# A change to a kernel

A Trainium2 kernel in raw Bass. Each change is traced through the code before it is run; then its result is given, and at the end why.

## The inputs

From the reference program:

~~~python
D_MODEL = 1024
BATCH = 1
SEQ = 512
DEPTH = 1
D_MIX = D_MODEL
POOL_WIDTH = D_MIX // 4
POOL_WINDOWS = (2, 4, 8, 16)
POOL_GROUP = POOL_WIDTH // len(POOL_WINDOWS)
ATT_WIDTH = D_MIX - POOL_WIDTH
HEAD_DIM = 64
N_ATT_HEADS = ATT_WIDTH // HEAD_DIM
DILATED_GROUPS = ((128, 1), (512, 4), (2048, 16))
ATT_BLOCK = 128
N_BUCKETS = 32
MAX_DISTANCE = 2048
N_EXPERTS = 32
TOP_K = 4
D_FF = D_MODEL
SWIGLU_LIMIT = 7.0
SWIGLU_ALPHA = 1.702
MOE_BLOCK = 128
RMS_EPS = 1e-5
NEG_INF = -1e30
kernel_name = 'hybrid_pool_dilated_attn_moe'
_drawn_inputs = setup_inputs
def setup_inputs(seed: int = 0) -> dict:
    key = jax.random.key(seed)
    ks = jax.random.split(key, 16)
    f32 = jnp.float32
    n_in = POOL_WIDTH + 3 * ATT_WIDTH
    nrm = lambda k, shape, scale: jax.random.normal(k, shape, f32) * scale
    return {
        'x': jax.random.normal(ks[0], (BATCH, SEQ, D_MODEL), f32),
        'norm1_g': 1.0 + nrm(ks[1], (DEPTH, D_MODEL), 0.05),
        'w_in': nrm(ks[2], (DEPTH, D_MODEL, n_in), D_MODEL ** -0.5),
        'pool_w': nrm(ks[3], (DEPTH, len(POOL_WINDOWS), POOL_GROUP, POOL_GROUP), POOL_GROUP ** -0.5),
        'pool_scale': 1.0 + nrm(ks[4], (DEPTH, POOL_WIDTH), 0.1),
        'rel_bias': nrm(ks[5], (N_BUCKETS, N_ATT_HEADS), 0.5),
        'w_out': nrm(ks[6], (DEPTH, D_MIX, D_MODEL), D_MIX ** -0.5),
        'norm2_g': 1.0 + nrm(ks[7], (DEPTH, D_MODEL), 0.05),
        'router_w': nrm(ks[8], (DEPTH, D_MODEL, N_EXPERTS), D_MODEL ** -0.5),
        'router_b': nrm(ks[9], (DEPTH, N_EXPERTS), 0.01),
        'w_gate_up': nrm(ks[10], (DEPTH, N_EXPERTS, D_MODEL, 2 * D_FF), D_MODEL ** -0.5),
        'b_gate_up': nrm(ks[11], (DEPTH, N_EXPERTS, 2 * D_FF), 0.02),
        'w_down': nrm(ks[12], (DEPTH, N_EXPERTS, D_FF, D_MODEL), D_FF ** -0.5),
        'b_down': nrm(ks[13], (DEPTH, N_EXPERTS, D_MODEL), 0.02),
        'final_g': 1.0 + nrm(ks[14], (D_MODEL,), 0.05),
    }
def setup_inputs(seed=0):
    import zlib
    import numpy as np
    out = dict(_drawn_inputs(seed))
    spreads = {}
    factors = {'b_gate_up': 5.538, 'b_down': 6.299}
    for name, (base, spread) in spreads.items():
        noise = np.random.default_rng([zlib.crc32(name.encode()), seed]).standard_normal(out[name].shape)
        drawn = base * np.exp(spread * noise) if base else spread * noise
        out[name] = __import__('jax').numpy.asarray(drawn.astype(out[name].dtype))
    for name, factor in factors.items():
        out[name] = (out[name] * factor).astype(out[name].dtype)
    return out
~~~

## The kernel

This version passes the check below. Parts that the changes do not touch are left out, as marked.

~~~python
import math
from contextlib import ExitStack
import concourse.bass as bass
import numpy as np
from concourse import mybir
F32 = mybir.dt.float32
F16 = mybir.dt.float16
I32 = mybir.dt.int32
U32 = mybir.dt.uint32
ALU = mybir.AluOpType
ACT = mybir.ActivationFunctionType
AX = mybir.AxisListType
P = 128
D = 1024
S = 512
TT = S // P
KT = D // P
POOL_W = 256
WINDOWS = (2, 4, 8, 16)
PG = POOL_W // 4
HEADS = 12
DH = 64
PAIRS = HEADS // 2
ATT_W = HEADS * DH
BUCKETS = 32
MAX_DIST = 2048
BRANCHES = ((128, 1), (512, 4), (2048, 16))
E = 32
TOPK = 4
FF = 1024
EPS = 1e-5
LIMIT = 7.0
ALPHA = 1.702
MASKED = -1e30
CH = 32
NCH = 3
JT = NCH * CH
BLOCKS = -(-S // JT)
LISTS = NCH + 1
PAIR = NCH
Q = D // 4
UNIT = 2048
RING = 18
MIX_RING = 12
MIXR = KT * S + 64
WORK = 12288
IN_UNITS = 10
OUT_UNITS = 4
PRE = IN_UNITS + OUT_UNITS
V_UNITS = 3
V_GROUPS = 2 * TT
GROUPS = V_GROUPS + 2 * (IN_UNITS - V_UNITS)
JOB_UNITS = 12
FREED = JOB_UNITS - 2
EARLY = 4
LEAST = 2
AHEAD = NCH - 1
HALF = 6
SOON = 2
JOBS_MAX = 56
COUNT_MAX = 2 + NCH * JOBS_MAX
FAR = 4096
SKIP = 16384
RLEN = 640
C_ID, C_TRI, C_ONE = 0, 128, 256
C_IOTA = 384
C_TOK = 416
C_CNT = 432
C_INVW = 464
C_SKIPJ = 466
C_PART = 467
C_TOK4 = 468
C_FIRST = 472
C_AFTER = 473
C_BEFORE = C_AFTER + 56
C_LIMITS = C_BEFORE + 56
C_EVEN = C_LIMITS + 5
C_SKIPG = C_EVEN + 32
C_LATER = C_SKIPG + 1
C_SLOT = C_LATER + E
C_END = C_SLOT + JT
ROWS = 5
BSPLIT = 4
BPIECE = 5 * Q // BSPLIT
BSTEP = CH // BSPLIT
def bucket_of(dist):
    exact = BUCKETS // 2
    nf = np.maximum(dist, 1).astype(np.float32)
    large = exact + (np.log(nf / np.float32(exact)) / np.float32(math.log(MAX_DIST / exact))
                     * np.float32(BUCKETS - exact)).astype(np.int32)
    return np.where(dist < exact, dist, np.minimum(large, BUCKETS - 1))
# ... lines 92 to 126 left out
def tri(i):
    return i * (i + 1) // 2
def program(nc, x, w_in, w_out, norm1, norm2, final_g, rel_bias, pool_w, pool_scale, router_w,
# ... lines 130 to 132 left out
    bias_by_dist = nc.dram_tensor("bias_by_dist", [HEADS, RLEN], F32).ap()
    h2_rows = nc.dram_tensor("h2_rows", [S * 4, Q], F32).ap()
    y_rows = nc.dram_tensor("y_rows", [S * TOPK * 4, Q], F32).ap()
    with ExitStack() as ctx:
        def sb(name, shape, dt=F32):
            return ctx.enter_context(nc.sbuf_tensor(name, shape, dt))
        def sem(name):
            return ctx.enter_context(nc.semaphore(name))
        def psum(name, banks):
            return ctx.enter_context(nc.psum_tensor(name, [P, 512 * banks], F32))
        bank01, bank2, bank3, bank4, bank56, bank7 = (psum("bank01", 2), psum("bank2", 1), psum("bank3", 1),
                                                      psum("bank4", 1), psum("bank56", 2), psum("bank7", 1))
        bank = [bank01[:, 0:512], bank01[:, 512:1024], bank2, bank3, bank4, bank56[:, 0:512], bank56[:, 512:1024], bank7]
        tail = {2: bank01, 3: bank56}
        arena = sb("arena", [P, MIX_RING * UNIT + MIXR + WORK])
        ring = arena[:, 0:RING * UNIT].rearrange("p (s n) -> p s n", s=RING)
# ... lines 149 to 153 left out
        cst = sb("cst", [P, C_END])
# ... lines 155 to 162 left out
        ident = cst[:, C_ID:C_ID + P]
# ... lines 164 to 204 left out
        before = work[:, o + 1248:o + 1280]
# ... lines 206 to 220 left out
        def ranked(k, t):
            return ring[:, 2 * k + t // 2, (t % 2) * D:(t % 2 + 1) * D]
        def final_rank(t):
            return ring[:, 6 + t // 2, (t % 2) * D:(t % 2 + 1) * D]
        def tail_diag(t, k):
            a = ((t - 2) * (TOPK - 1) + k - 1) * P
            return ring[:, MIX_RING + 1, a:a + P]
        def final_sum(t):
            return tail[t][:, :] if t in tail else xs[:, t, :]
        def final_out(t):
            return ring[:, 8 + t // 2, (t % 2) * D:(t % 2 + 1) * D]
# ... lines 232 to 238 left out
        xT = hT[:, 2:4, :].rearrange("p a (c n) -> p (a c) n", c=2)
# ... lines 240 to 244 left out
        two_full = [sem(f"two_full{u}") for u in range(0, JOB_UNITS, 2)]
# ... lines 246 to 273 left out
        op_done = sem("op_done")
# ... lines 275 to 281 left out
        first_done, x_first = sem("first_done"), sem("x_first")
        out_used = sem("out_used")
        x2_done = sem("x2_done")
# ... lines 285 to 311 left out
        def logit_bank(t):
            return bank[6][:, t * E:(t + 1) * E] if t < TT - 1 else bank[7][:, 0:E]
        def part_bank(t):
            return bank[7][:, P:2 * P] if t < TT - 1 else bank[1][:, 2 * P:3 * P]
        def mix_slot(n):
            return (n + MIX_RING - IN_UNITS + KT) % MIX_RING
        block = ctx.enter_context(nc.Block())
        @block.sync
        def _(sp):
            def groups_before(n):
                return V_GROUPS + 2 * max(n - V_UNITS, 0)
            def load_x(t):
                sp.dma_start(xs[:, t, :], xv[t]).then_inc(x_in[t], 16)
            load_x(0)
            sp.dma_start(cst[:, :], consts).then_inc(cst_in, 16)
            load_x(1)
            for n in range(PRE):
# ... lines 329 to 345 left out
            def ring_slot(half, u):
                return u + JOB_UNITS if half and u < HALF else u
            def wait_read(job, u, low=None):
                if u + 2 == KT:
                    sp.wait_ge(gu_done, low + AHEAD)
                elif u + 2 == JOB_UNITS:
                    sp.wait_ge(dn_done, low + AHEAD)
                else:
                    sp.wait_ge(units_used, job * FREED + (u + 2 - (u >= KT)))
            def load_two(e, u, half):
                if u < KT:
                    src = w_gate_up[bass.ds(e, 1)].rearrange("e (p m k) n -> (e m) p (k n)", p=P, k=2)[u // 2]
                else:
                    src = w_down[bass.ds(e, 1)].rearrange("e (p m k) n -> (e m) p (k n)", p=P, k=4)[(u - KT) // 2]
                a = ring_slot(half, u)
                sp.dma_start(ring[:, a:a + 2, :].rearrange("p u n -> p (u n)"), src).then_inc(two_full[u // 2], 16)
            for n in range(0, KT, 2):
                sp.wait_ge(proj_done, groups_before(IN_UNITS - KT + n + 2))
                load_two(0, n, 0)
            sp.wait_ge(pv_done, PAIRS)
            sp.wait_ge(two_full[1], 16)
            load_two(1, 2, 1)
            sp.wait_ge(out_used, 2)
# ... lines 369 to 372 left out
            sp.dma_start(h2_rows.rearrange("(t p r) q -> t p (r q)", t=TT, p=P)[TT - 1], hbuf[:, (TT - 1) % 2, :])\
                .then_inc(h2_last, 16)
            sp.wait_ge(two_full[0], 16)
            load_two(1, 0, 1)
            for c in range(NCH):
# ... lines 378 to 381 left out
            sp.wait_ge(h2_last, 16)
            sp.wait_ge(two_full[2], 16)
            load_two(1, 4, 1)
            sp.wait_ge(jobs_done, 2)
            def load_part(e, job, half, units, free_of, low=None):
                for u in units:
                    wait_read(free_of, u, low)
                    sp.sem_inc(waited_sp, 1)
                    sp.wait_ge(two_full[u // 2], job * 16)
                    sp.sem_inc(waited_sp, 1)
                    load_two(e, u, half)
            def counted(job):
                return sp.value_load(jobs_i[0:1, 3, bass.ds(job, 1)], min_val=4, max_val=COUNT_MAX)
            def expert(job):
                return sp.value_load(jobs_i[0:1, 0, bass.ds(job, 1)], min_val=0, max_val=E - 1)
            ahead, rest, late = range(0, EARLY, 2), range(EARLY, HALF, 2), range(HALF, JOB_UNITS, 2)
            def two_jobs(pair, halves, first=False):
                for half in halves:
                    job = pair * 2 + (1 + half)
                    e_next = expert(pair * 2 + (2 + half))
                    load_part(e_next, pair * 2 + (2 + half), half, ahead, pair * 2 + half)
                    if first:
                        load_part(e_next, pair * 2 + (2 + half), half, rest, pair * 2 + half)
                    load_part(expert(job), job, 1 - half, late, pair * 2 + half, counted(job))
                    if not first:
                        load_part(e_next, pair * 2 + (2 + half), half, rest, pair * 2 + half)
# ... lines 408 to 420 left out
            def jobs_before(col):
                return sp.value_load(njobs_i[0:1, col:col + 1], min_val=E - 2, max_val=JOBS_MAX - 2)
            def read_rank(k):
                sp.wait_ge(units_used, more * 2 * FREED + 2 * (k + 1))
                sp.sem_inc(waited_sp, 1)
                sp.dma_start(ring[:, 2 * k:2 * k + 2, :].rearrange("p u (t d) -> p (u t) d", d=D), by_rank[k])\
                    .then_inc(ranks_in[k], 16)
# ... lines 428 to 448 left out
        def _(pe):
# ... lines 450 to 455 left out
            def transposes(src, groups, parts=range(2)):
                for g in parts:
                    if groups >= 2:
                        pe.wait_ge(tr_act if g == 0 else tr_dve, groups // 2)
                    for k in range(4):
                        mm = pe.transpose(bank[4 + g][:, k * P:(k + 1) * P],
                                          src[:, (4 * g + k) * P:(4 * g + k + 1) * P], ident)
                    mm.then_inc(tr_done, 1)
            def flip_h(t):
                pe.wait_ge(h_done, t + 1)
                transposes(hbuf[:, t % 2, :], 2 * t)
            groups = [0]
            def projection_bank():
                n = groups[0]
                groups[0] += 1
                if n >= 2:
                    pe.wait_ge(proj_act, n - 1)
                return bank[n % 2]
            def project_unit(unit):
                pe.wait_ge(mix_full[mix_slot(unit)], 16)
                for half in range(2):
                    w = ring[:, mix_slot(unit), :].rearrange("p (k n) -> p k n", k=KT)
                    b = projection_bank()
                    for k in range(KT):
                        mm = pe.matmul(b[:, :], w[:, k, half * P:(half + 1) * P], hT[:, k, :],
                                       start=(k == 0), stop=(k == KT - 1))
                        if k == KT - 1:
                            mm.then_inc(proj_done, 1)
                        if k % 4 == 3:
                            yield
# ... lines 486 to 500 left out
            def scores(pr, i):
                n = TT * pr + i
                if n >= 1:
                    pe.wait_ge(score_read, n)
                else:
                    pe.wait_ge(r_copied, 2)
                for h in range(2):
                    r = slice(h * DH, (h + 1) * DH)
                    mm = pe.matmul(bank[2 + h][:, 0:(i + 1) * P], qk[r, pr % 2, 0, i * P:(i + 1) * P],
                                   qk[r, pr % 2, 1, 0:(i + 1) * P], start=True, stop=True)
                mm.then_inc(score_done, 1)
            def flip(pr, i):
                n = TT * pr + i
                pe.wait_ge(norm_done, 2 * (n + 1))
                if n >= 1:
                    pe.wait_ge(pt_dve, n)
                    pe.wait_ge(pt_act, n)
                for h in range(2):
                    for kb in range(i + 1):
                        a = (tri(i) + kb) * P
                        mm = pe.transpose(bank[4 + h][:, kb * P:(kb + 1) * P], prob[:, h, a:a + P], ident)
                mm.then_inc(pt_done, 1)
            def values(pr, i):
# ... lines 524 to 534 left out
                if i == TT - 1:
                    mm.then_inc(pv_done, 1)
            def project_out(t, n, ks):
                b = bank[2 * (t % 2) + n][:, :]
                for k in ks:
                    s = mix_slot(IN_UNITS + k // 2)
                    if t == 0 and n == 0 and k % 2 == 0:
                        pe.wait_ge(mix_full[s], 16 * ((IN_UNITS + k // 2) // MIX_RING + 1))
                    c = (k % 2) * D + n * 512
                    mm = pe.matmul(b, mixT[:, k, t * P:(t + 1) * P], ring[:, s, c:c + 512],
                                   start=(k == 0), stop=(k == KT - 1))
                    if n == 1 and k == KT - 1:
                        mm.then_inc(op_done, 1)
                    elif t == TT - 1 and n == 0 and k == KT - 1:
                        mm.then_inc(op_half, 1)
                    elif t == TT - 1 and n == 1 and k % 2 == 1:
                        mm.then_inc(out_used, 1)
            def first_tile_parts():
                pe.wait_ge(proj_act, GROUPS)
                pe.wait_ge(pool_out, 2)
                pe.wait_ge(att_out, PAIRS - 3)
                for u in range(2 * (KT - 2)):
                    k, n = u // 2, u % 2
                    if k == KT - 3 and n == 0:
                        pe.wait_ge(att_out, PAIRS - 2)
                    project_out(0, n, range(k, k + 1))
                    if u % 3 == 2:
                        yield
            def second_tile_parts():
                pe.wait_ge(score_read, TT * PAIRS)
                for k in range(KT - 2):
                    for n in range(2):
                        project_out(1, n, range(k, k + 1))
                    if k % 2 == 1:
                        yield
                pe.wait_ge(att_out, PAIRS - 1)
                for tile in range(2):
                    for n in range(2):
                        project_out(tile, n, range(KT - 2, KT - 1))
                yield
# ... lines 575 to 581 left out
            for a in range(2):
                mm = pe.matmul(bank[2 + a][0:HEADS, 0:RLEN // 2], relb[:, :],
                               sel_sb[:, a * RLEN // 2:(a + 1) * RLEN // 2], start=True, stop=True)
            mm.then_inc(r_mm, 1)
            for _ in project_unit(V_UNITS + 1):
                pass
            for it in range(PAIRS + 1):
# ... lines 589 to 604 left out
                        values(it - 1, i)
                for _ in ahead:
                    pass
                if it in (1, 2):
                    m = it - 1
                    if m == 0:
                        pe.wait_ge(pooled, 4)
                    else:
                        pe.wait_ge(pool_out, 1)
                    for g in range(2):
                        r = slice(g * PG, (g + 1) * PG)
                        mm = pe.matmul(bank[7][r, :], pw[r, m, :], pa[r, m, 8:8 + S], start=True, stop=True)
                    mm.then_inc(poolmm, 1)
            def keep_warm(n, cols=512):
                for _ in range(n):
                    pe.matmul(bank[5][:, 0:cols], ident, cst[:, 0:cols], start=True, stop=True)
            def flip_h2(t):
                pe.wait_ge(x2_done, t + 1)
                transposes(xs[:, t, :], 2 * (TT + t))
            def route(t):
                pe.wait_ge(tr_act, TT + t + 1)
                pe.wait_ge(tr_dve, TT + t + 1)
                if t == 0:
                    pe.wait_ge(router_scaled, 1)
                for k in range(KT):
                    j = k % 4
                    mm = pe.matmul(part_bank(t)[j * E:(j + 1) * E, :], rw[:, k, 0:E], hT[:, k, t * P:(t + 1) * P],
                                   start=(k < 4), stop=(k >= 4), tile_position=(0, j * E))
                    if t == TT - 1 and k == KT // 2 - 1:
                        mm.then_inc(half_routed, 1)
                mm.then_inc(route_done, 1)
            def merge(t):
                pe.wait_ge(part_copied, t + 1)
                if 0 < t < TT - 1:
                    pe.wait_ge(lg_copied, t)
                if t == SOON:
                    pe.wait_ge(early_idx, 1)
                pe.matmul(logit_bank(t), part[:, t % 2, :], stack, start=True, stop=True).then_inc(lg_done, 1)
            pe.wait_ge(pool_out, 2)
            pe.wait_ge(att_out, PAIRS)
# ... lines 645 to 653 left out
            project_out(2, 1, range(KT))
            route(0)
            flip_h2(1)
            merge(0)
            pe.wait_ge(x2_done, 2)
            def ranks(tiles, b):
                for t in tiles:
                    for u in range(t + 1):
                        mm = pe.matmul(b[:, t * E:(t + 1) * E], tri16 if u == t else ones16, mask[:, u, :],
                                       start=(u == 0), stop=(u == t))
                return mm
            def counts(tiles, b):
                for t in range(tiles):
                    mm = pe.matmul(b, ones16, mask[:, t, :], start=(t == 0), stop=(t == tiles - 1))
                return mm
            last = TT - 1
            def out_step(k, n):
                project_out(last, n, range(k, k + 1))
            for k in range(2):
                for n in range(2):
                    out_step(k, n)
            route(1)
            out_step(2, 0)
            merge(1)
            out_step(2, 1)
            flip_h2(2)
            out_step(3, 0)
            out_step(3, 1)
            pe.wait_ge(mask_done, SOON)
            pe.wait_ge(x2_done, SOON + 1)
            ranks(range(SOON), bank[1])
            counts(SOON, bank[1][:, SOON * E:(SOON + 1) * E]).then_inc(early_ranked, 1)
            for k in range(KT // 2, KT - 2):
                out_step(k, 0)
            pe.wait_ge(early_hot, 1)
            for t in range(SOON):
                mm = pe.matmul(bank[6][:, P:P + 3], hot[:, t, 0:P], pcol[:, t, :], start=(t == 0), stop=(t == SOON - 1))
            mm.then_inc(early_mm, 1)
            for k in range(KT - 2, KT):
                out_step(k, 0)
            route(2)
            out_step(KT // 2, 1)
            merge(2)
            out_step(KT // 2 + 1, 1)
            out_step(KT // 2 + 2, 1)
            pe.wait_ge(x2_half, 1)
            transposes(xs[:, last, :], 2 * (TT + last), range(1))
            out_step(KT - 1, 1)
            pe.wait_ge(x2_done, TT)
            transposes(xs[:, last, :], 2 * (TT + last), range(1, 2))
            route(last)
            merge(last)
            def indices(job):
                pe.wait_ge(hot_done, job + 1)
                for c in range(LISTS):
                    for t in range(TT):
                        mm = pe.matmul(bank[7][:, 4 * c:4 * c + 3], hot[:, t, c * P:(c + 1) * P], pcol[:, t, :],
                                       start=(t == 0), stop=(t == TT - 1))
                mm.then_inc(idx_mm, 1)
            def job_table():
                pe.wait_ge(jdiag_done, 1)
                pe.matmul(bank[6][:, 0:ROWS * JOBS_MAX], ones, jdiag, start=True, stop=True).then_inc(jobs_mm, 1)
            def soon_gates(ks):
                for k in ks:
                    if k % 2 == 0:
                        pe.wait_ge(two_full[k // 2], 16)
                    w = ring[:, k, :].rearrange("p (g n) -> p g n", g=2)
                    for j in range(4):
                        pe.matmul(bank[0][j * CH:(j + 1) * CH, :].rearrange("p (g n) -> p g n", g=2),
                                  xT[:, 0, k * CH:(k + 1) * CH], w[:, :, j * Q:(j + 1) * Q],
                                  start=(k == 0), stop=False, tile_position=(0, j * CH))
            pe.wait_ge(x_first, 1)
            soon_gates(range(0, 3))
            pe.wait_ge(mask_done, TT)
            ranks(range(SOON, TT), bank[4]).then_inc(rank_mm, 1)
            counts(TT, bank[1][:, 0:E]).then_inc(cnt_mm, 1)
            soon_gates(range(3, 4))
            indices(0)
            soon_gates(range(4, KT - 1))
            pe.wait_ge(first_done, 1)
            first_chunks = pe.value_load(njobs_i[0:1, 7:8], min_val=LEAST, max_val=NCH)
            keep_warm(4)
            def run_job(job, half, chunks, low, first=False):
                full = job * 16 + 16
                def unit(u):
                    return ring[:, u + JOB_UNITS if half and u < HALF else u, :]
                def gate_step(c, k, freed=None):
                    w = unit(k).rearrange("p (g n) -> p g n", g=2)
                    for j in range(4):
                        mm = pe.matmul(bank[c][j * CH:(j + 1) * CH, :].rearrange("p (g n) -> p g n", g=2),
                                       xT[:, c, k * CH:(k + 1) * CH], w[:, :, j * Q:(j + 1) * Q],
                                       start=(k == 0), stop=(k == KT - 1), tile_position=(0, j * CH))
                    if k == KT - 1:
                        mm.then_inc(gu_done, 1)
                    elif freed or (c == 0 and freed is None):
                        mm.then_inc(units_used, freed or 1)
                def gate_rest(c):
                    for k in range((KT - 1 if c == 0 else KT - 2) if first else KT // 2, KT):
                        if c > 0 and k % 2 == 0:
                            pe.wait_ge(two_full[k // 2], full)
                        gate_step(c, k, 1 if first and c == 1 else None)
                def down_third(k):
                    w = unit(KT + k // 2)[:, (k % 2) * D:(k % 2 + 1) * D]
                    for j in range(4):
                        mm = pe.matmul(bank[4][j * CH:(j + 1) * CH, 0:Q], aT_third[:, k, :], w[:, j * Q:(j + 1) * Q],
                                       start=(k == 0), stop=(k == KT - 1), tile_position=(0, j * CH))
                    if k == KT - 1:
                        mm.then_inc(dn_done, 1)
                def down_pair(k):
                    w = unit(KT + k // 2)[:, (k % 2) * D:(k % 2 + 1) * D]
                    for g in range(2):
                        mm = pe.matmul(bank[3][g * 2 * CH:(g + 1) * 2 * CH, :],
                                       aT_pair[:, k].rearrange("p c s -> p (c s)"), w[:, g * 2 * Q:(g + 1) * 2 * Q],
                                       start=(k == 0), stop=(k == KT - 1), tile_position=(0, g * 2 * CH))
                        if k == KT - 1:
                            mm.then_inc(dn_done, 1)
                    if k % 2 == 1 and k < KT - 1:
                        mm.then_inc(units_used, 1)
                if first:
                    pe.wait_ge(x_first, 2)
                    gate_step(1, 0, 0)
                    job_table()
                    pe.wait_ge(x_first, NCH)
                    with pe.If(chunks > 2):
                        gate_step(2, 0)
                        gate_step(2, 1)
                    gate_step(1, 1, 2)
                else:
                    pe.wait_ge(x_done, job + 1)
                def gate_units(ks):
                    for k in ks:
                        if k % 2 == 0:
                            pe.wait_ge(two_full[k // 2], full)
                        with pe.If(chunks > 2):
                            gate_step(2, k)
                        gate_step(1, k, 1 if first else None)
                        if not first:
                            gate_step(0, k)
# ... lines 792 to 800 left out
                with pe.If(chunks > 2):
                    pe.wait_ge(act_done, low + (AHEAD - 2))
                    for k in range(KT):
                        if k % 4 == 0:
                            pe.wait_ge(two_full[(KT + k // 2) // 2], full)
                        down_third(k)
                with pe.Else():
                    keep_warm(3)
                pe.wait_ge(act_done, low + AHEAD)
                for k in range(KT):
                    if k % 4 == 0:
                        pe.wait_ge(two_full[(KT + k // 2) // 2], full)
                    down_pair(k)
            def listed_job(job, half):
                run_job(job, half,
                        pe.value_load(jobs_i[0:1, 2, bass.ds(job, 1)], min_val=LEAST, max_val=NCH),
                        pe.value_load(jobs_i[0:1, 3, bass.ds(job + 1, 1)], min_val=4, max_val=COUNT_MAX))
            run_job(0, 0, first_chunks, first_chunks + 2, first=True)
            pe.wait_ge(jobs_done, 2)
            pairs = pe.value_load(njobs_i[0:1, 0:1], min_val=E // 2, max_val=JOBS_MAX // 2 - 1)
# ... lines 821 to 824 left out
            def tail_part(t, by, rows, first, last):
                for a in range(2):
                    c = slice(a * D // 2, (a + 1) * D // 2)
                    mm = pe.matmul(tail[t][:, c], by, rows[:, c], start=first, stop=last)
                return mm
            pe.wait_ge(tail_scaled, 1)
            for n, t in enumerate(tail):
                pe.wait_ge(tail_ready, n + 1)
                tail_part(t, ident, xs[:, t, :], True, False)
            for k in range(1, TOPK - 1):
                pe.wait_ge(ranks_in[k], 16)
                for t in tail:
                    tail_part(t, tail_diag(t, k), ranked(k, t), False, False)
            for t in tail:
                pe.wait_ge(last_in[t], 16)
                tail_part(t, tail_diag(t, TOPK - 1), final_rank(t), False, True).then_inc(tail_done, 1)
        @block.scalar
        def _(act):
# ... lines 843 to 846 left out
            def square(src, n):
                act.activation(sq_junk, src, ACT.Square, accum_out=ssq[:, n % TT:n % TT + 1]).then_inc(ssq_done, 1)
            def root(n, k):
                act.activation(rstd[:, n % TT:n % TT + k], ssq[:, n % TT:n % TT + k], ACT.Sqrt,
                               bias=eps, scale=1.0 / D).then_inc(sqrt_done, k)
            def copy_h(t):
                act.wait_ge(tr_done, 2 * t + 1)
                act.activation(hT[:, 0:4, t * P:(t + 1) * P], bank[4][:, :].rearrange("p (k s) -> p k s", k=4),
                               ACT.Copy).then_inc(tr_act, 1)
# ... lines 856 to 865 left out
            def copy_group(dst, width, scale=1.0):
                n = copies[0]
                copies[0] += 1
                act.wait_ge(proj_done, n + 1)
                act.activation(dst, bank[n % 2][:, 0:width], ACT.Copy, scale=scale).then_inc(proj_act, 1)
            def copy_q(pr):
                copy_group(qk[:, pr % 2, 0, :], S, DH ** -0.5)
            def copy_k(pr):
                copy_group(qk[:, pr % 2, 1, :], S)
# ... lines 875 to 911 left out
            def copy_h2(t):
                act.wait_ge(tr_done, 2 * (TT + t) + 1)
                act.activation(hT[:, 0:4, t * P:(t + 1) * P], bank[4][:, :].rearrange("p (k s) -> p k s", k=4),
                               ACT.Copy).then_inc(tr_act, 1)
            def sum_squares2(t):
                act.wait_ge(x2_done, t + 1)
                act.wait_ge(ssq_done, TT + t)
                square(xs[:, t, :], TT + t)
                act.wait_ge(ssq_done, TT + t + 1)
                root(TT + t, 1)
            def copy_part(t):
                act.wait_ge(route_done, t + 1)
                act.activation(part[:, t % 2, :], part_bank(t), ACT.Copy).then_inc(part_copied, 1)
# ... lines 925 to 936 left out
            def load_bias(e):
                act.dma_start(bias_row[0:P:BSTEP, :], biases[bass.ds(e * 4 * BSPLIT, 4 * BSPLIT), :])\
                    .then_inc(bias_in, 16)
# ... lines 940 to 949 left out
                def sigmoid(c):
                    act.wait_ge(gate_clamped, low + (AHEAD - c))
                    act.activation(sg[:, c % 2, :], gu[:, c % 2, 0:Q], ACT.Sigmoid, scale=ALPHA)\
                        .then_inc(sig_done, 1)
# ... lines 954 to 974 left out
        def _(pool):
            steps = [0]
            def link(ins):
                ins.then_inc(pstep, 1)
                steps[0] += 1
                pool.wait_ge(pstep, steps[0])
# ... lines 981 to 989 left out
            def load_table(pr):
                src = bass.AP(bias_by_dist.tensor, 2 * pr * RLEN, [[1, P], [RLEN, 2], [1, S]])
                pool.dma_start(btab[:, pr % 2, :, :], src).then_inc(bt_in[pr % 2], 16)
# ... lines 993 to 1029 left out
            def gather(c, done):
                pool.indirect_dma_start(xg[:, c, :], None, h2_rows,
                                        bass.IndirectOffsetOnAxis(ap=idx_g[:, c:c + 1], axis=0),
                                        bounds_check=last_token, oob_is_err=False).then_inc(done, 16)
            pool.wait_ge(lg_done, SOON)
            pool.memset(xg[:, 0, :], 0.0).then_inc(early_zero, 1)
# ... lines 1036 to 1039 left out
            pool.indirect_dma_start(xg[:, 0, :], None, h2_rows[0:SOON * P * 4, :],
                                    bass.IndirectOffsetOnAxis(ap=idx_g[:, 0:1], axis=0),
                                    bounds_check=soon_token, oob_is_err=False).then_inc(gathered_first[0], 16)
            pool.wait_ge(half_routed, 1)
            pool.memset(xg[:, 1:NCH, :], 0.0).then_inc(xg_zero, 1)
# ... lines 1045 to 1051 left out
            njobs = pool.value_load(njobs_i[0:1, 1:2], min_val=E, max_val=JOBS_MAX - 2)
            pool.wait_ge(x_first, NCH)
            with pool.Fori(0, njobs) as job:
                next_chunks = pool.value_load(jobs_i[0:1, 2, bass.ds(job + 1, 1)], min_val=LEAST, max_val=NCH)
# ... lines 1056 to 1064 left out
                pool.indirect_dma_start(y_rows, bass.IndirectOffsetOnAxis(ap=idx_s[:, 0:1], axis=0), yb_third, None,
                                        bounds_check=last_row, oob_is_err=False).then_inc(scattered, 16)
                pool.wait_ge(y_done, job + 2)
                pool.sem_inc(waited_pool, 1)
                pool.indirect_dma_start(y_halves, bass.IndirectOffsetOnAxis(ap=idx_s[:, 1:2], axis=0), yb_pair, None,
                                        bounds_check=last_pair, oob_is_err=False).then_inc(scattered, 16)
            pool.wait_ge(gathered, pool.value_load(jobs_i[0:1, 4, bass.ds(njobs, 1)], min_val=32,
                                                   max_val=16 * COUNT_MAX))
        @block.vector
        def _(dve):
            steps = [0]
            def link(ins):
                ins.then_inc(step, 1)
                steps[0] += 1
                dve.wait_ge(step, steps[0])
# ... lines 1080 to 1086 left out
            def norm(t, phase):
                if t >= 2 or phase:
                    dve.wait_ge(tr_done, 2 * min(phase * TT + t - 1, TT))
                if phase and t >= 2:
                    dve.wait_ge(h2_out[t % 2], 16 * (t // 2))
                dve.scalar_tensor_tensor(hbuf[:, t % 2, :], xs[:, t, :], rstd[:, t:t + 1], gain[:, :],
                                         ALU.mult, ALU.mult).then_inc(h_done, 1)
            def copy_h(t, phase):
                dve.wait_ge(tr_done, 2 * (phase * TT + t + 1))
                dve.tensor_copy(hT[:, 4:8, t * P:(t + 1) * P], bank[5][:, :].rearrange("p (k s) -> p k s", k=4))\
                    .then_inc(tr_dve, 1)
# ... lines 1098 to 1109 left out
            def invert(n):
                dve.wait_ge(exp_done, 2 * (n + 1))
                if n:
                    dve.wait_ge(norm_done, 2 * n)
                dve.reciprocal(row_inv, row_sum).then_inc(inv_done, 1)
# ... lines 1115 to 1151 left out
            link(dve.tensor_copy(pcol[:, :, 0], cst[:, C_TOK4:C_TOK4 + TT]))
            link(dve.tensor_scalar(pcol[:, :, 2], cst[:, C_TOK4:C_TOK4 + TT], 0.0, 1.0, ALU.mult, ALU.add))
            def residual(t, parts=range(2)):
                last = t == TT - 1
# ... lines 1156 to 1166 left out
            def norm2(t):
                dve.wait_ge(sqrt_done, TT + t + 1)
                link(dve.reciprocal(rstd[:, t:t + 1], rstd[:, t:t + 1]))
                if t == 0:
                    dve.wait_ge(gain_in, 32)
                norm(t, 1)
            def choose_top(t):
                dve.wait_ge(lg_done, t + 1)
                dve.scalar_tensor_tensor(logits[:, t, :], logit_bank(t), rstd[:, t:t + 1], rb[:, :],
                                         ALU.mult, ALU.add).then_inc(lg_copied, 1)
                dve.wait_ge(lg_copied, t + 1)
                link(dve.max(top[:, t, :], logits[:, t, :]))
                link(dve.max_index(topi[:, t, :], top[:, t, :], logits[:, t, :]))
            def choose_mask(t, n=1):
                shape = [P, n, TOPK, E]
                link(dve.tensor_tensor(chose[:, t:t + n], iota.unsqueeze(1).unsqueeze(1).broadcast_to(shape),
                                       topi[:, t:t + n, 0:TOPK].unsqueeze(3).broadcast_to(shape), ALU.is_equal))
                by_expert = chose[:, t:t + n].rearrange("p t k e -> p t e k")
                with nc.allow_low_precision(reason="sums of one 1 at the most"):
                    dve.tensor_reduce(mask[:, t:t + n, :], by_expert, AX.X, ALU.add).then_inc(mask_done, n)
            def choose_place(t):
                dve.wait_ge(mask_done, t + 1)
                link(dve.tensor_tensor_scan(pos4[:, t, :], ones[:, 0:E], mask[:, t, :], -1.0, ALU.mult, ALU.add))
                link(dve.tensor_scalar(pos4[:, t, :], pos4[:, t, :], 4.0, tok[:, t, 0:1], ALU.mult, ALU.add))
            def choose(t):
                choose_top(t)
                choose_mask(t)
                choose_place(t)
            def job_columns(e, n, wait):
                wait(dve.tensor_scalar(job_r, rank[:, :, bass.ds(e, 1)].rearrange("p t e -> p (t e)"),
                                       jobs_f[:, 1, bass.ds(n, 1)] if n is not None else 0.0, float(FAR),
                                       ALU.subtract, ALU.add))
                dve.tensor_copy(pcol[:, :, 1], pos4[:, :, bass.ds(e, 1)].rearrange("p t e -> p (t e)"))
                for t in range(TT):
                    ins = dve.tensor_scalar(hot[:, t, :], slot, job_r[:, t:t + 1], None, ALU.is_equal)
                ins.then_inc(hot_done, 1)
            def job_rows(n, wait):
                dve.wait_ge(idx_mm, n + 1)
                rows = bank[7][:, 0:4 * LISTS].rearrange("p (c n) -> p c n", c=LISTS)
                wait(dve.tensor_copy(job_p.unsqueeze(2), rows[:, :, 2:3]))
                wait(dve.scalar_tensor_tensor(idx_t, job_p.unsqueeze(2).broadcast_to([P, LISTS, 2]), float(-SKIP),
                                              rows[:, :, 0:2],
                                              ALU.mult, ALU.add))
                dve.tensor_scalar(idx_g, idx_t[:, 0:NCH, 0], cst[:, C_SKIPJ:C_SKIPJ + 1], None, ALU.add)\
                    .then_inc(idx_done, 1)
            def rank_tiles(a, b, sums):
                link(dve.scalar_tensor_tensor(rank[:, a:b, :], mask[:, a:b, :], float(-FAR),
                                              sums[:, a * E:b * E].rearrange("p (t e) -> p t e", t=b - a),
                                              ALU.mult, ALU.add))
            def first_columns(a, b, back, done):
                link(dve.tensor_scalar(job_r[:, a:b], rank[:, a:b, 0], back, float(FAR), ALU.subtract, ALU.add))
                dve.tensor_copy(pcol[:, a:b, 1], pos4[:, a:b, 0])
                for t in range(a, b):
                    ins = dve.tensor_scalar(hot[:, t, :], slot, job_r[:, t:t + 1], None, ALU.is_equal)
                ins.then_inc(done, 1)
            def flip_x(c, done=None):
                ins = dve.transpose(xT[:, c, :], xg[:, c, :].rearrange("p (i k) -> p k i", k=KT))
                if done is not None:
                    ins.then_inc(done, 1)
            def flip_first(c):
                dve.wait_ge(gathered_first[c], 16)
                flip_x(c, x_first)
            residual(0)
            norm2(0)
# ... lines 1231 to 1240 left out
            first_columns(0, SOON, 0.0, early_hot)
            link(dve.tensor_scalar(lacking, bank[1][:, SOON * E:SOON * E + 1], float(CH), 0.0, ALU.subtract, ALU.min))
            copy_h(2, 1)
            dve.wait_ge(early_mm, 1)
            link(dve.tensor_copy(job_p[:, 0:1], bank[6][:, P + 2:P + 3]))
            link(dve.scalar_tensor_tensor(idx_t[:, 0, 0:1], job_p[:, 0:1], float(-SKIP), bank[6][:, P:P + 1],
                                          ALU.mult, ALU.add))
            dve.tensor_scalar(idx_g[:, 0:1], idx_t[:, 0, 0:1], cst[:, C_SKIPJ:C_SKIPJ + 1], None, ALU.add)\
                .then_inc(early_idx, 1)
            residual(3, range(1))
            choose(2)
            residual(3, range(1, 2))
            flip_first(0)
            copy_h(3, 1)
            norm2(3)
            choose(3)
            dve.wait_ge(rank_mm, 1)
            rank_tiles(SOON, TT, bank[4])
            first_columns(SOON, TT, lacking, hot_done)
            dve.wait_ge(cnt_mm, 1)
            link(dve.tensor_copy(cnt, bank[1][:, 0:E]))
            link(dve.tensor_tensor(cnt[:, 0:1], cnt[:, 0:1], lacking, ALU.subtract))
            dve.tensor_scalar(rank[:, SOON:TT, 0], rank[:, SOON:TT, 0], lacking, None, ALU.subtract)
            dve.tensor_scalar(njobs_i[:, 7:8], cnt[:, 0:1], float(LEAST * CH), float(LEAST), ALU.is_gt, ALU.add)\
                .then_inc(first_done, 1)
            job_rows(0, link)
            shape = [P, E, BLOCKS - 1]
            link(dve.tensor_tensor(over, cnt.unsqueeze(2).broadcast_to(shape),
                                   cst[:, C_LIMITS:C_LIMITS + BLOCKS - 1].unsqueeze(1).broadcast_to(shape), ALU.is_gt))
            link(dve.tensor_reduce(nblk, over, AX.X, ALU.add))
            link(dve.tensor_tensor(nblk, nblk, cst[:, C_LATER:C_LATER + E], ALU.add))
            link(dve.tensor_tensor_scan(blk_end, ones[:, 0:E], nblk, 0.0, ALU.mult, ALU.add))
            part = cst[:, C_PART:C_PART + 1]
            link(dve.tensor_scalar(before, blk_end, part, 0.0, ALU.is_le, ALU.add, accum_out=jcol[:, 0:1]))
            link(dve.tensor_tensor_reduce(tmp32, before, nblk, 1.0, 0.0, ALU.mult, ALU.add, jcol[:, 1:2]))
            link(dve.tensor_scalar(jcol[:, 0:1], jcol[:, 0:1], float(E - 1), cst[:, C_FIRST:C_FIRST + 1],
                                   ALU.min, ALU.add))
            link(dve.tensor_scalar(tmp32, iota, jcol[:, 0:1], None, ALU.is_equal))
            link(dve.tensor_tensor_reduce(tmp32, tmp32, cnt, 1.0, 0.0, ALU.mult, ALU.add, jcol[:, 2:3]))
            flip_first(1)
            link(dve.tensor_scalar(jcol[:, 3:4], jcol[:, 1:2], part, float(-JT), ALU.subtract, ALU.mult))
            link(dve.tensor_scalar(jcol[:, 6:7], jcol[:, 0:1], 2.0, float(JT), ALU.is_lt, ALU.mult))
            link(dve.tensor_scalar(jcol[:, 3:4], jcol[:, 3:4], jcol[:, 6:7], 0.0, ALU.add, ALU.max))
            link(dve.tensor_tensor(jcol[:, 4:5], jcol[:, 2:3], jcol[:, 3:4], ALU.subtract))
            link(dve.tensor_scalar(jcol[:, 5:6], jcol[:, 4:5], float(LEAST * CH), float(LEAST), ALU.is_gt, ALU.add))
            flip_first(2)
            before_j, after_j = cst[:, C_BEFORE:C_BEFORE + JOBS_MAX], cst[:, C_AFTER:C_AFTER + JOBS_MAX]
            for n, (sums, col) in enumerate(((ident[:, 0:JOBS_MAX], 0), (ident[:, 0:JOBS_MAX], 3),
                                             (ident[:, 0:JOBS_MAX], 5), (before_j, 5), (after_j, 5))):
                ins = dve.tensor_scalar(jdiag[:, n * JOBS_MAX:(n + 1) * JOBS_MAX], sums,
                                        jcol[:, col:col + 1], None, ALU.mult)
            ins.then_inc(jdiag_done, 1)
            pairs = st[:, 60:61]
            dve.tensor_scalar(njobs_i[:, 3:5], blk_end[:, E - 3:E - 1], 2.0, None, ALU.add)
            link(dve.tensor_scalar(tmp32, cst[:, C_EVEN:C_EVEN + E], blk_end[:, E - 1:E], 0.0, ALU.is_lt, ALU.add,
                                   accum_out=pairs))
            dve.tensor_scalar(njobs_i[:, 2:3], pairs, 1.0, None, ALU.subtract)
            dve.tensor_scalar(njobs_i[:, 5:6], pairs, 2.0, -1.0, ALU.mult, ALU.add)
            dve.tensor_scalar(njobs_i[:, 6:7], pairs, 2.0, None, ALU.subtract)
            dve.tensor_scalar(njobs_i[:, 1:2], pairs, 2.0, None, ALU.mult)
            dve.tensor_copy(njobs_i[:, 0:1], pairs).then_inc(jobs_done, 1)
            dve.wait_ge(jobs_mm, 1)
            table = bank[6][:, 0:ROWS * JOBS_MAX].rearrange("p (r n) -> p r n", r=ROWS)
            link(dve.tensor_copy(jobs_f[:, :, :], table))
            dve.tensor_copy(jobs_i[:, :, :], jobs_f[:, :, :]).then_inc(jobs_done, 1)
            gv = gates.rearrange("p (t k) -> p t k", t=TT)
            job_columns(1, None, link)
            link(dve.tensor_copy(keep_s, idx_t[:, :, 1]))
# ... lines 1309 to 1324 left out
            def begin_job(job, link_job):
                dve.wait_ge(y_done, job + 1)
                dve.wait_ge(bias_in, job * 16 + 16)
                dve.sem_inc(waited_dve, 1)
                for n in range(BSPLIT - 1):
                    dve.stream_shuffle(bt[:, n * BPIECE:(n + 1) * BPIECE], bias_row[:, :], [n * BSTEP] * CH)
                last = [(BSPLIT - 1) * BSTEP] * CH
                dve.stream_shuffle(bt[:, 4 * Q - (BPIECE - Q):], bias_row[:, 0:BPIECE - Q], last)
                dve.stream_shuffle(bt_third, bias_row[:, BPIECE - Q:], last).then_inc(bias_spread, 1)
                job_rows(job + 1, link_job)
                dve.wait_ge(bias_spread, job + 1)
                dve.sem_inc(waited_dve, 1)
# ... lines 1337 to 1353 left out
            def scatter_rows(job, link_job):
                dve.wait_ge(scattered, job * 32 + 32)
                dve.tensor_scalar(idx_s[:, 0:1], keep_s[:, 2:3], cst[:, C_SKIPJ:C_SKIPJ + 1], None, ALU.add)
                link_job(dve.tensor_scalar(idx_s[:, 1:2], keep_s[:, PAIR:PAIR + 1], cst[:, C_SKIPG:C_SKIPG + 1], 0.5,
                                           ALU.add, ALU.mult))
            def add_biases(chunks, low):
                dve.sem_inc(waited_dve, 1)
                with dve.If(chunks > 2):
                    dve.wait_ge(dn_done, low + (AHEAD - 2))
                    dve.tensor_tensor(yb_third, bank[4][:, 0:Q], bt_third, ALU.add).then_inc(third_done, 1)
                with dve.Else():
                    dve.sem_inc(third_done, 1)
                dve.wait_ge(dn_done, low + AHEAD)
                dve.tensor_tensor(yb_pair, bank[3][:, :], bt[:, 2 * Q:4 * Q], ALU.add).then_inc(y_done, 1)
            with dve.Fori(0, before_last) as job:
                inner[0] = 0
                def link_job(ins):
                    ins.then_inc(step, 1)
                    inner[0] += 1
                    dve.wait_ge(step, job * STEPS + (base + inner[0]))
# ... lines 1374 to 1395 left out
            def link_end(ins):
                ins.then_inc(step, 1)
                inner[0] += 1
                dve.wait_ge(step, before_last * STEPS + (base + inner[0]))
            def add_rank(k, t, rows):
                return dve.scalar_tensor_tensor(xs[:, t, :], rows, gv[:, t, k:k + 1], xs[:, t, :], ALU.mult, ALU.add)
# ... lines 1402 to 1439 left out
STEPS = 5
def kernel(x, norm1_g, w_in, pool_w, pool_scale, rel_bias, w_out, norm2_g, router_w, router_b,
# ... lines 1442 to 1444 left out
    def a(t):
        return np.ascontiguousarray(np.asarray(t))
# ... lines 1447 to 1455 left out
    cst, sel = constants()
# ... lines 1457 to 1469 left out
    for name, t in ins.items():
        t = np.ascontiguousarray(t)
        arrays[f"in_{name}"] = t
        args.append(nc.dram_tensor(f"in_{name}", t.shape, mybir.dt.from_np(t.dtype), kind="ExternalInput").ap())
    out = nc.dram_tensor("out_0", (S, D), F32, kind="ExternalOutput").ap()
# ... lines 1475 to 1478 left out
~~~

## The check

Each version is built for the chip and then run in the instruction-level simulator with its race detector on. The run must end, and the outputs must be finite and agree with the reference within bounds. A version can fail by a data race, a semaphore race, a deadlock, NaN or inf, wrong values, a read of memory that it has not written, or a refusal by the build. The simulator fills memory that was never written with NaN and refuses most reads of bytes that still belong to an earlier tile. The race detector takes semaphore waits and drains, with what follows from them, as order. Queue order serves between TensorE's matmuls and transposes, except in the row-tile case below; on another engine it does not order a compute instruction's write after an earlier compute instruction's read, whatever the distance. It also counts as data races, when nothing orders them, two engines on one PSUM bank and 32-partition quadrant, reads included; two matmuls from different row tiles of one tiling mode into one bank and quadrant; and two Pool instructions in which different Q7 cores both read or both write the same 16 partitions, the cores being counted from each operand's start partition. A wait on an engine's compute instruction covers its earlier compute instructions. Most reads of SBUF or PSUM bytes last written under another tensor's name are refused, padding included.

## Change 1, to the kernel above

~~~diff
--- before.py
+++ after.py
@@ -617,7 +617,7 @@
                     mm.then_inc(poolmm, 1)
             def keep_warm(n, cols=512):
                 for _ in range(n):
-                    pe.matmul(bank[5][:, 0:cols], ident, cst[:, 0:cols], start=True, stop=True)
+                    pe.matmul(bank[3][:, 0:cols], ident, cst[:, 0:cols], start=True, stop=True)
             def flip_h2(t):
                 pe.wait_ge(x2_done, t + 1)
                 transposes(xs[:, t, :], 2 * (TT + t))
@@ -666,6 +666,15 @@
                 for t in range(tiles):
                     mm = pe.matmul(b, ones16, mask[:, t, :], start=(t == 0), stop=(t == tiles - 1))
                 return mm
+            def soon_gates(ks):
+                for k in ks:
+                    if k % 2 == 0:
+                        pe.wait_ge(two_full[k // 2], 16)
+                    w = ring[:, k, :].rearrange("p (g n) -> p g n", g=2)
+                    for j in range(4):
+                        pe.matmul(bank[0][j * CH:(j + 1) * CH, :].rearrange("p (g n) -> p g n", g=2),
+                                  xT[:, 0, k * CH:(k + 1) * CH], w[:, :, j * Q:(j + 1) * Q],
+                                  start=(k == 0), stop=False, tile_position=(0, j * CH))
             last = TT - 1
             def out_step(k, n):
                 project_out(last, n, range(k, k + 1))
@@ -699,9 +708,13 @@
             pe.wait_ge(x2_half, 1)
             transposes(xs[:, last, :], 2 * (TT + last), range(1))
             out_step(KT - 1, 1)
+            keep_warm(1)
             pe.wait_ge(x2_done, TT)
             transposes(xs[:, last, :], 2 * (TT + last), range(1, 2))
+            pe.wait_ge(x_first, 1)
+            soon_gates(range(0, 1))
             route(last)
+            keep_warm(1, 256)
             merge(last)
             def indices(job):
                 pe.wait_ge(hot_done, job + 1)
@@ -713,17 +726,7 @@
             def job_table():
                 pe.wait_ge(jdiag_done, 1)
                 pe.matmul(bank[6][:, 0:ROWS * JOBS_MAX], ones, jdiag, start=True, stop=True).then_inc(jobs_mm, 1)
-            def soon_gates(ks):
-                for k in ks:
-                    if k % 2 == 0:
-                        pe.wait_ge(two_full[k // 2], 16)
-                    w = ring[:, k, :].rearrange("p (g n) -> p g n", g=2)
-                    for j in range(4):
-                        pe.matmul(bank[0][j * CH:(j + 1) * CH, :].rearrange("p (g n) -> p g n", g=2),
-                                  xT[:, 0, k * CH:(k + 1) * CH], w[:, :, j * Q:(j + 1) * Q],
-                                  start=(k == 0), stop=False, tile_position=(0, j * CH))
-            pe.wait_ge(x_first, 1)
-            soon_gates(range(0, 3))
+            soon_gates(range(1, 3))
             pe.wait_ge(mask_done, TT)
             ranks(range(SOON, TT), bank[4]).then_inc(rank_mm, 1)
             counts(TT, bank[1][:, 0:E]).then_inc(cnt_mm, 1)
@@ -732,7 +735,7 @@
             soon_gates(range(4, KT - 1))
             pe.wait_ge(first_done, 1)
             first_chunks = pe.value_load(njobs_i[0:1, 7:8], min_val=LEAST, max_val=NCH)
-            keep_warm(4)
+            job_table()
             def run_job(job, half, chunks, low, first=False):
                 full = job * 16 + 16
                 def unit(u):
@@ -772,7 +775,6 @@
                 if first:
                     pe.wait_ge(x_first, 2)
                     gate_step(1, 0, 0)
-                    job_table()
                     pe.wait_ge(x_first, NCH)
                     with pe.If(chunks > 2):
                         gate_step(2, 0)
@@ -1257,13 +1259,13 @@
             dve.wait_ge(rank_mm, 1)
             rank_tiles(SOON, TT, bank[4])
             first_columns(SOON, TT, lacking, hot_done)
+            job_rows(0, link)
             dve.wait_ge(cnt_mm, 1)
             link(dve.tensor_copy(cnt, bank[1][:, 0:E]))
             link(dve.tensor_tensor(cnt[:, 0:1], cnt[:, 0:1], lacking, ALU.subtract))
             dve.tensor_scalar(rank[:, SOON:TT, 0], rank[:, SOON:TT, 0], lacking, None, ALU.subtract)
             dve.tensor_scalar(njobs_i[:, 7:8], cnt[:, 0:1], float(LEAST * CH), float(LEAST), ALU.is_gt, ALU.add)\
                 .then_inc(first_done, 1)
-            job_rows(0, link)
             shape = [P, E, BLOCKS - 1]
             link(dve.tensor_tensor(over, cnt.unsqueeze(2).broadcast_to(shape),
                                    cst[:, C_LIMITS:C_LIMITS + BLOCKS - 1].unsqueeze(1).broadcast_to(shape), ALU.is_gt))
@@ -1277,19 +1279,19 @@
                                    ALU.min, ALU.add))
             link(dve.tensor_scalar(tmp32, iota, jcol[:, 0:1], None, ALU.is_equal))
             link(dve.tensor_tensor_reduce(tmp32, tmp32, cnt, 1.0, 0.0, ALU.mult, ALU.add, jcol[:, 2:3]))
-            flip_first(1)
             link(dve.tensor_scalar(jcol[:, 3:4], jcol[:, 1:2], part, float(-JT), ALU.subtract, ALU.mult))
             link(dve.tensor_scalar(jcol[:, 6:7], jcol[:, 0:1], 2.0, float(JT), ALU.is_lt, ALU.mult))
             link(dve.tensor_scalar(jcol[:, 3:4], jcol[:, 3:4], jcol[:, 6:7], 0.0, ALU.add, ALU.max))
             link(dve.tensor_tensor(jcol[:, 4:5], jcol[:, 2:3], jcol[:, 3:4], ALU.subtract))
             link(dve.tensor_scalar(jcol[:, 5:6], jcol[:, 4:5], float(LEAST * CH), float(LEAST), ALU.is_gt, ALU.add))
-            flip_first(2)
             before_j, after_j = cst[:, C_BEFORE:C_BEFORE + JOBS_MAX], cst[:, C_AFTER:C_AFTER + JOBS_MAX]
             for n, (sums, col) in enumerate(((ident[:, 0:JOBS_MAX], 0), (ident[:, 0:JOBS_MAX], 3),
                                              (ident[:, 0:JOBS_MAX], 5), (before_j, 5), (after_j, 5))):
                 ins = dve.tensor_scalar(jdiag[:, n * JOBS_MAX:(n + 1) * JOBS_MAX], sums,
                                         jcol[:, col:col + 1], None, ALU.mult)
             ins.then_inc(jdiag_done, 1)
+            flip_first(1)
+            flip_first(2)
             pairs = st[:, 60:61]
             dve.tensor_scalar(njobs_i[:, 3:5], blk_end[:, E - 3:E - 1], 2.0, None, ALU.add)
             link(dve.tensor_scalar(tmp32, cst[:, C_EVEN:C_EVEN + E], blk_end[:, E - 1:E], 0.0, ALU.is_lt, ALU.add,
~~~

### Trace

1. Hunks in order.
 - `keep_warm` targets `bank[3]` instead of `bank[5]`.
 - `soon_gates` is defined earlier, with the same text.
 - Tile 3: `keep_warm(1)` is added after `out_step(KT - 1, 1)`. `wait_ge(x_first, 1)` and `soon_gates(range(0, 1))` come before `route(last)`, and `keep_warm(1, 256)` before `merge(last)`.
 - The old `soon_gates(range(0, 3))` becomes `range(1, 3)`, without its wait.
 - `keep_warm(4)` becomes `job_table()` (bank 6, `jdiag_done`), which is removed from `run_job`.
 - Vector: `job_rows(0, link)` moves before `wait_ge(cnt_mm, 1)`.
 - Vector: `flip_first(1)` and `flip_first(2)` move behind `jdiag_done`.

2. Bank map. `bank = [bank01[:, 0:512], bank01[:, 512:1024], bank2, bank3, bank4, ...]`, so `bank[3]` is the tensor `bank3`, 512 fp32 columns on 128 partitions. Its users are `scores` (h = 1), `project_out` with odd t and n = 1, and `down_pair`.

3. Does the first new `keep_warm(1)` meet live data? `project_out` uses `bank[2 * (t % 2) + n]`. For t = 3, n = 1 that is 2 + 1 = 3. `out_step(KT - 1, 1)` is k = 7, with `stop=True` and `mm.then_inc(op_done, 1)`. At that point `bank[3]` holds the finished right half of tile 3's output projection. The next PE instruction is now `pe.matmul(bank[3][:, 0:512], ident, cst[:, 0:512], start=True, stop=True)`, with no wait between. It overwrites all 512 columns.

4. Who reads that half? `residual(3, range(1, 2))` on the vector queue. Its body is left out, so its operands are not quoted. Still, the projection's result is in PSUM only, `op_done` announces it, and `x2_done` (TT for tile 3) is the acknowledgement that PE waits for afterwards. The added matmul stands before `pe.wait_ge(x2_done, TT)`. The preceding wait, `x2_half` >= 1, is met before the last n = 1 step is issued, so it can cover only the first half. The consumer cannot start before `op_done`, raised by the k = 7 matmul, and the overwriting matmul follows that one on the same queue. Nothing orders it after the consumer's read. The Trainium skill's PSUM page says that TensorE writing while another engine reads one bank and quadrant is a collision, and all four quadrants are shared here. The race exists on every schedule, and the identity product would also replace the values.

5. `keep_warm(1, 256)` before `merge(last)`. It comes after `wait_ge(x2_done, TT)`, so the tile 3 read of bank 3 is over. The next printed writer is `down_pair`, on the same queue with `start=True`. This one closes.

6. `keep_warm(3)` in the `Else` of `run_job` also moves to bank 3. For job j + 1 it stands before `wait_ge(act_done, low + AHEAD)`. The read `yb_pair, bank[3][:, :]` of job j must precede it. The lines ordering that are partly left out, so this stays open.

7. Can the earlier `wait_ge(x_first, 1)` hang? The vector queue runs `residual(3, range(1, 2))`, `flip_first(0)`, `copy_h(3, 1)`. `flip_first(0)` needs `gathered_first[0]`, whose gather depends on `early_idx`, set before `residual(3, range(1))`. The pool needs `lg_done` >= 2, from `merge(1)`. None of these needs `route(last)`. `half_routed` is raised in `route(last)`, but it gates only Pool's work from the `xg[:, 1:NCH]` memset on, issued after the first gather. No cycle.

8. `soon_gates(range(0, 1))` writes `bank[0]` with k = 0, `start=True`. Tile 2's half in bank 0 was read before `x2_done` reached 3, already waited. `part_bank(3)` is bank 1, a different bank. k = 1, 2 then accumulate with `start=False`, and nothing printed writes bank 0 between. `two_full[0]` at 16 is waited at k = 0, and unit 1 is in the same load. Closed.

9. `job_rows(0, link)` moved earlier. It waits `idx_mm` >= 1. PE issues `counts(...)`, then `soon_gates(range(3, 4))`, then `indices(0)`, which needs `hot_done` >= 1 from `first_columns`, already issued. No cycle. It writes `job_p`, `idx_t` and `idx_g`, and reads bank 7.

10. `job_table()` before job 0. It needs `jdiag_done`, which now depends on neither later flip. Its write to bank 6 follows `first_done`, which is behind `choose(3)` and the bank 6 reads of tiles 0 to 2. `x_first` still reaches 2 and 3 afterwards, since the flips need gathers 1 and 2, fed by `idx_done` and by `half_routed`. Closed.

11. Weighing. Step 4 is met first and holds on every schedule: an unordered TensorE write into `bank3` against the vector read of tile 3's projection. Wrong values would follow from the same line, but the race detector is expected to report first. Step 6 is a possible second case. The reordering elsewhere appears sound. Forecast: a data race.

Verdict before the run: it fails with a data race (chance of passing: 3 in 100).

### Result

The version failed with a data race.

~~~text
PsumBankConflict: PSUM bank conflict (core 0): DVE READ(bank3) and the earlier PE WRITE(bank3) both use PSUM bank 3, partitions 0-31, and nothing orders them: the earlier instruction is PE instruction #668 and engine DVE is only synchronized with PE instructions through #667.
Prior Instruction I-1848 :  PE Matmult out=[dt.float32@bank3_set:[[512, 128], [1, 512]]] in=[dt.float32@cst_set:[[751, 128], [1, 512]], dt.float32@cst_set:[[751, 128], [1, 128]]] start_tensor_calc=True stop_tensor_calc=True tile_size=(128, 128) tile_position=(0, 0) 
Current Instruction I-3883 : DVE TensorTensor wait:S[op_done]>=4 out=[dt.float32@xs_set+3584:[[4096, 128], [1, 512]]] in=[dt.float32@bank3_set:[[512, 128], [1, 512]], dt.float32@xs_set+3584:[[4096, 128], [1, 512]]] op=AluOpType.add  update:S[x2_done]++1
~~~

## Trying a fix

Step 4 found it: the message's PE Matmult on `bank3`, columns 512, is the added `keep_warm(1)`, #668. The DVE add waiting `op_done` >= 4 covers only #667, the final projection matmul. Bank 5 also removes step 6's doubt about `keep_warm(3)` and keeps the added call.

~~~diff
--- before.py
+++ after.py
@@ -618,5 +618,5 @@
             def keep_warm(n, cols=512):
                 for _ in range(n):
-                    pe.matmul(bank[3][:, 0:cols], ident, cst[:, 0:cols], start=True, stop=True)
+                    pe.matmul(bank[5][:, 0:cols], ident, cst[:, 0:cols], start=True, stop=True)
             def flip_h2(t):
                 pe.wait_ge(x2_done, t + 1)
~~~

Before the first added call, `x2_half` likely orders `copy_h(2, 1)`, the last bank 5 read. Before the 256-column call, `route(last)` waits for `tr_dve` 8, covering `copy_h(3, 1)`. The next transpose into bank 5 follows on the TensorE queue. Inside the jobs the bank is the one that passed before. The remaining risk is the reordered `job_table` and flips, whose buffers are partly left out. No count changes, so a pass is likely. Chance of passing: 90 in 100.

The patched version passed the check.

The run confirms that the bank 3 conflict is gone and that the version passes in the simulator; it was not run on a chip. The patch cures the fault. It gives up the change's new target bank for every `keep_warm` call and keeps both added calls and the reordering. That `x2_half` covers `copy_h(2, 1)` rests on `residual`, whose body is left out, but the first added call does not need it: `route(2)` stands before that call and waits for `tr_dve` >= 7, the count that `copy_h(2, 1)` raises. No run tested the `Else` call alone.

## Why change 1 failed

The rule is in both the message and the Trainium skill's PSUM page: two engines on one bank and quadrant must be ordered. Before the change the printed lines had no warming matmul between the last projection step and `pe.wait_ge(x2_done, TT)`, and `keep_warm` wrote bank 5, which `project_out` never uses.

A chip would be harmed: the PSUM page measures collisions as error 1004 with wrong reads, and even without overlap the product can replace the sum before it is read. This kernel on a chip: not run.

The trace in hindsight. The forecast was right, and step 4 decided it.

Step 2 is false: "Its users are `scores` (h = 1), `project_out` with odd t and n = 1, and `down_pair`" leaves out the `relb` matmul into `bank[2 + a]`, a = 1.

Step 5 is false: "The next printed writer is `down_pair`"; when `chunks > 2` fails, `keep_warm(3)` in the `Else` writes bank 3 first.

Step 4 had no view of the residual's body; the message supplies its operands and its wait. Step 6's doubt about bank 3 in later jobs stays unsettled, since the run stopped earlier; the patched version does not have it, as `keep_warm` writes bank 5 there. The pass supports the reorderings of steps 7 to 10 in the simulator.

To carry over. When a dummy matmul is added or retargeted, list for each call site the last real result in that PSUM bank and the quadrants written, and check that a wait, direct or through other engines, orders the dummy after the last read of that result. Having issued the final matmul on the same queue is not enough.
